# A change to a kernel

A Trainium2 kernel in raw Bass. Each change is traced through the code before it is run; then its result is given, and at the end why.

## The inputs

From the reference program:

~~~python
D_MODEL = 1024
BATCH = 1
SEQ = 256
DEPTH = 2
GRID_W = 64
CTX_LEN = 256
N_EVEN = (DEPTH + 1) // 2
N_ODD = DEPTH // 2
EPS = 1e-6
GLA_HEADS = 4
GLA_DK = D_MODEL // 16
GLA_DV = D_MODEL // 8
GLA_RANK = 16
GLA_TAU = 16.0
GLA_CHUNK = 64
ML_HEADS = 4
ML_D = D_MODEL // 8
ML_CONV = 3
ML_CHUNK = 64
D_INNER = 2 * D_MODEL
SSD_HEADDIM = 64
SSD_HEADS = D_INNER // SSD_HEADDIM
SSD_GROUPS = 4
SSD_HPG = SSD_HEADS // SSD_GROUPS
SSD_STATE = 128
SSD_CONV = 3
SSD_CHUNK = 128
D_FF = 2816
FFN_CONV = 3
GLA_QK = GLA_HEADS * GLA_DK
GLA_V = GLA_HEADS * GLA_DV
ML_W = ML_HEADS * ML_D
EVEN_SIZES = (GLA_QK, GLA_QK, GLA_V, GLA_V, ML_W, ML_W, ML_W, ML_W, 4 * ML_HEADS)
EVEN_IN = sum(EVEN_SIZES)
SSD_BC = SSD_GROUPS * SSD_STATE
SSD_CONV_CH = D_INNER + 2 * SSD_BC
ODD_SIZES = (D_INNER, SSD_CONV_CH, 2 * SSD_HEADS)
ODD_IN = sum(ODD_SIZES)
DEPTH_2 = 1
HEAD_DIM = 64
BRANCH_WIDTH = D_MODEL // 2
N_BRANCHES = 4
Q_BLOCK = 128
FOX_HEADS = BRANCH_WIDTH // HEAD_DIM
LRU_BLOCKS = 8
def setup_inputs(seed=0):
    out = dict(first_inputs(seed))
    for name, value in second_inputs(seed + 1).items():
        if name != "x":
            out[name + "_2"] = value
    return out
def setup_inputs(seed=0):
    import zlib
    import numpy as np
    out = dict(_drawn_inputs(seed))
    spreads = {}
    factors = {'norm_ffn_g': 2.996,
     'ffn_conv_b': 6.872,
     'gla_ab': 7.436,
     'ml_conv_b': 8.0,
     'gla_norm_g': 7.282,
     'ml_norm_g': 3.371,
     'ssd_conv_b': 6.172,
     'ssd_d': 6.419,
     'ssd_norm_g': 3.463,
     'b_forget_2': 21.368,
     'qn_a_2': 8.0,
     'kn_a_2': 8.0,
     'conv_b_2': 5.325,
     'b_rg_a_2': 180.331,
     'b_rg_x_2': 62.397,
     'qn_c_2': 8.0,
     'kn_c_2': 8.0,
     'cmp_pos_2': 29.034,
     'ln_v_g_2': 7.893,
     'b_spatial_2': 2.904}
    for name, (base, spread) in spreads.items():
        noise = np.random.default_rng([zlib.crc32(name.encode()), seed]).standard_normal(out[name].shape)
        drawn = base * np.exp(spread * noise) if base else spread * noise
        out[name] = jnp.asarray(drawn.astype(out[name].dtype))
    for name, factor in factors.items():
        out[name] = (out[name] * factor).astype(out[name].dtype)
    return out
~~~

## The kernel

This version passes the check below. Parts that the changes do not touch are left out, as marked.

~~~python
from contextlib import ExitStack, contextmanager
import numpy as np
import concourse.bass as bass
from concourse import mybir
F32 = mybir.dt.float32
F32R = mybir.dt.float32r
BF16 = mybir.dt.bfloat16
I32 = mybir.dt.int32
ALU = mybir.AluOpType
ACT = mybir.ActivationFunctionType
AX = mybir.AxisListType
P = 128
D = 1024
KD = D // P
CTX, LAT = 256, 256
T = CTX + LAT
# ... lines 17 to 27 left out
MH, MD = 4, 128
SH, SP, SN, SG = 32, 64, 128, 4
SI = SH * SP
KI = SI // P
HD = 64
NH = 8
# ... lines 34 to 41 left out
AHEAD = 1
# ... lines 43 to 71 left out
MOD_FIRST = 16
MOD_PE = 4
# ... lines 74 to 92 left out
COLUMNS = [
# ... lines 94 to 106 left out
class Count:
    def __init__(self, sem):
        self.sem, self.base, self.total = sem, 0, 0
    def up(self, n=1):
        self.total += n
        return self.sem, n
    def at(self, n):
        return self.sem, self.base + n
    def now(self):
        return self.sem, self.total
class Kit:
    def __init__(self, nc, ctx, dram):
        self.nc, self.dram = nc, dram
        self.scopes = [ctx]
        self.n_taken = 0
        def sb(name, shape, dtype=F32):
            return ctx.enter_context(nc.sbuf_tensor(name, shape, dtype))
# ... lines 124 to 128 left out
        self.cols = sb("columns", [P, N_COLS])
        self.mod = sb("modulation", [P, 2, 48, 2])
        self.ident = sb("identity", [P, P])
        self.ones = sb("ones", [P, P])
        self.tri_f = sb("tri_f", [P, P])
        self.tri_b = sb("tri_b", [P, P])
        self.small = sb("small", [P, 8])
        self.bank = ctx.enter_context(nc.psum_tensor("banks", [P, BANKS, 512], F32))
        def count(name):
            return Count(ctx.enter_context(nc.semaphore(name)))
        self.loaded = [count(f"weights_loaded{i}") for i in range(RING)]
        self.mod_done = count("modulation_steps")
        self.high_done = count("weights_high_done")
        self.low_done = count("weights_low_done")
        self.used = count("weights_used")
        self.done = count("products_done")
        self.cmp_loaded, self.rg_loaded = count("compression_loaded"), count("recurrence_loaded")
        self.spatial_loaded = count("spatial_loaded")
# ... lines 147 to 152 stand in the diff
        self.n_product_blocks, self.last_place = 0, MOD_FIRST
        self.pool = [count(f"stage_signal{i}") for i in range(80)]
        self.free = list(self.pool)
        self.issued = 0
    def col(self, name, i=0, n=1, rows=slice(0, P)):
        return self.cols[rows, COL[name] + i:COL[name] + i + n]
    def counts(self, n):
        return [self.free.pop() for _ in range(n)]
# ... lines 161 to 175 left out
    def take(self, *shape, dtype=F32):
        self.n_taken += 1
        t = self.scopes[-1].enter_context(self.nc.sbuf_tensor(f"m{self.n_taken}", [P, int(np.prod(shape))], dtype))
        names = "abcde"[:len(shape)]
        if len(shape) == 1:
            return t[:]
        return t[:].rearrange(f"p ({' '.join(names)}) -> p {' '.join(names)}", **dict(zip(names[1:], shape[1:])))
    def sum_squares(self, t0):
        return self.bank[:, BANKS - 1, 0:T - t0]
    def h_parts(self, width, k, a=0, b=None):
        b = width if b is None else b
        return self.h_hi[:, k * width + a:k * width + b], self.h_lo[:, k * width + a:k * width + b]
# ... lines 188 to 197 left out
class Link:
    def __init__(self, eng, step):
        self.eng, self.step = eng, step
    def __call__(self, ins):
        ins.then_inc(*self.step.up())
        self.eng.wait_ge(*self.step.now())
def rsqrt(act, link, out, total, eps, scale):
    link(act.activation(out, total, ACT.Ln, bias=eps, scale=scale))
    return act.activation(out, out, ACT.Exp, scale=-0.5)
# ... lines 207 to 210 left out
class Product:
    def __init__(self, out, tile, a, start, stop, ends, n=1, moving=False):
        self.out, self.tile, self.a, self.start, self.stop, self.ends = out, tile, a, start, stop, ends
        self.n, self.moving = n, moving
class Item:
    def __init__(self, products, empty, on="act", conv=None):
        self.products, self.empty, self.on, self.conv, self.of_posts, self.made = products, empty, on, conv, False, None
class Conv:
    def __init__(self, n, centre, bias, taps, finish, post=None):
        self.n, self.centre, self.bias, self.taps, self.finish, self.post = n, centre, bias, taps, finish, post
# ... lines 221 to 223 left out
def token_products(K, tile, width_h, tokens, width, cols=None):
# ... lines 225 to 233 left out
def run_products(K, rounds, mods=None, prepare=None, beside=None, banks=BANKS, acc_slots=8, fill=0, tail=0):
# ... lines 235 to 238 left out
def _run_products(K, rounds, mods, prepare, beside, banks, acc_slots, fill, tail):
    nc = K.nc
    free_act, free_dve, tapped, finished, multiplied, cast, posted, vector_step = K.counts(8)
# ... lines 242 to 244 left out
    rank, count = [], {"act": 0, "dve": 0}
# ... lines 246 to 285 left out
    ahead = parts_due(first + last_of[convs[-1]]) + AHEAD if convs and convs[-1] + 1 < len(items) else 0
# ... lines 287 to 291 left out
        K.release[PLACE[PRODUCT_BLOCKS[g]]] = K.low_done.now()
# ... lines 293 to 295 left out
    K.last_place = last_place
# ... lines 297 to 544 left out
    def __init__(self):
        self.open = {}
# ... lines 547 to 550 left out
    def gpsimd(self, pool):
        pass
# ... lines 553 to 568 left out
    def __init__(self, K, cond):
        self.K, self.cond = K, cond
        self.unread = K.take(D, dtype=BF16)
        self.turned = K.take(KD, 2)
        self.planned = K.mod_done.total
# ... lines 574 to 589 left out
        K, j = self.K, b - FIRST_TILE["mod0"] // TPB
# ... lines 591 to 597 left out
        K = self.K
# ... lines 599 to 607 left out
        K = self.K
# ... lines 609 to 613 left out
        K = self.K
# ... lines 615 to 647 left out
def residual_items(K, segment, nk, a, t0, gate, mixed=1):
    first, items = FIRST_TILE[segment], []
    for n in range(KD):
        def empty(dve, link, bank, n=n):
# ... lines 652 to 664 left out
    def __init__(self, K, t0, gain, shift_scale=None, rows=None, rstd=None, plain=None):
        self.rows, self.known, self.plain = rows, rstd, plain
        self.K, self.t0, self.gain, self.shift_scale, self.n = K, t0, gain, shift_scale, KD
    def take(self, rows):
        K, self.width = self.K, T - self.t0
        *self.place, self.rstd, amp = (self.rows or rows)[:KD + 2]
        if self.known is not None:
            self.rstd = self.known
        self.amp = amp[:, 0:2 * KD].rearrange("p (w k) -> p w k", k=KD)
        self.rooted, self.scaled, self.normed, self.whole, self.high, self.ready, self.scalar_step = K.counts(7)
        if self.plain is not None:
            self.rstd, amp = rows[0:2]
            self.amp = amp[:, 0:2 * KD].rearrange("p (w k) -> p w k", k=KD)
            self.place = [self.plain[:, k, :] for k in range(KD)]
        else:
            self.parts = [K.h_parts(self.width, k) for k in range(KD)]
# ... lines 681 to 683 left out
        K = self.K
# ... lines 685 to 689 left out
        K, t0 = self.K, self.t0
# ... lines 691 to 717 left out
        K = self.K
# ... lines 719 to 725 left out
        K = self.K
# ... lines 727 to 748 left out
class SumSquares(Beside):
    def __init__(self, K, t0, beside=True, first=0):
        Beside.__init__(self)
        self.first = first
        self.K, self.t0, self.beside = K, t0, beside
        self.squared, self.added, self.summed = K.counts(3)
        if not first:
            self.place([K.take(T - t0) for _ in range(3 if beside else 2)])
    def place(self, rows):
        self.sq, self.acc = rows[0:2], rows[-1]
# ... lines 759 to 770 left out
    def total(self, pe, squares, start, stop):
        return pe.matmul(self.K.sum_squares(self.t0), self.K.ones[:], squares, start=start, stop=stop)
# ... lines 773 to 779 left out
        self.before = emptied
# ... lines 781 to 797 left out
class GainedSums(SumSquares):
    def __init__(self, K, t0, first, gain):
        SumSquares.__init__(self, K, t0, True, first)
        self.gain = gain
# ... lines 802 to 804 left out
    def square(self, act, k, made):
        K, n = self.K, T - self.t0
        act.wait_ge(*made)
        if k >= 3:
            act.wait_ge(*self.added.at(k - 2))
        if k == 0:
            act.preload_act_table_set(LOG_EXP)
        out, x = self.acc if k == 0 else self.sq[k % 2], K.x[:, k, self.t0:T]
        act.activation(out[:, 0:n], x, ACT.Square)
        act.activation(out[:, n:2 * n], x, ACT.Square, scale=K.col(self.gain, k)).then_inc(*self.squared.up())
    def total(self, pe, squares, start, stop):
# ... lines 816 to 823 stand in the diff
        pass
    def scalar_first(self, act):
# ... lines 826 to 836 stand in the diff
            self.made_by(dve, i)
    def vector(self, dve):
        for i, (whole, hi, lo) in enumerate(self.pairs):
            self.made_by(dve, i + self.LEAD)
            dve.wait_ge(*self.high.at(i + 1))
            dve.tensor_tensor(lo, whole, hi.bitcast(F32), ALU.subtract).then_inc(*self.ready.up())
class NormaliseTwice(Normalise):
    def __init__(self, K, t0, first_gain, gain, rows, rstd):
        Normalise.__init__(self, K, t0, gain, None, rows)
        self.first_gain, self.first_rstd = first_gain, rstd
    def take(self, rows):
        K, n = self.K, T - self.t0
        *self.place, self.rstd, self.both = self.rows[:KD + 2]
        self.gains = K.take(KD)
        self.gained, self.logged, self.squared, self.summed = K.counts(4)
        self.rooted, self.normed, self.high, self.ready, self.scalar_step, self.vector_step = K.counts(6)
        self.parts = [K.h_parts(n, k) for k in range(KD)]
        self.sums = [K.bank[:, BANKS - 1, a * n:a * n + n] for a in range(2)]
    def scalar_first(self, act):
        K = self.K
        eps, link = K.small[:, 0:1], Link(act, self.scalar_step)
        link(act.activation(self.rstd, self.sums[0], ACT.Ln, bias=eps, scale=1.0 / D))
        act.activation(self.both, self.rstd, ACT.Exp, scale=-1.0).then_inc(*self.logged.up())
        act.activation(self.first_rstd, self.rstd, ACT.Exp, scale=-0.5)
        act.wait_ge(*self.squared.at(1))
        act.activation(self.both, self.both, ACT.Ln, bias=eps, scale=1.0 / D).then_inc(*self.gained.up())
        act.wait_ge(*self.summed.at(1))
        act.activation(self.rstd, self.rstd, ACT.Exp, scale=-0.5).then_inc(*self.rooted.up())
# ... lines 865 to 871 left out
        K, link = self.K, Link(dve, self.vector_step)
# ... lines 873 to 882 left out
def setup(K, modulator, f, a2):
    nc = K.nc
    filled, loads, tokens, ones, rooted = K.counts(5)
    sums = SumSquares(K, 0, False)
    on_tensor, blocks = blocks_of("mod0")[:MOD_PE], blocks_of("mod0")[MOD_PE:MOD_FIRST]
# ... lines 888 to 939 left out
    def __init__(self, hi, lo):
        self.hi, self.lo = hi, lo
# ... lines 942 to 947 left out
def feed_forward(K, layer, t0, mods=None):
# ... lines 949 to 980 left out
        parts = ending.of([(f[name][:, j, :], *K.h_parts(T, base + j))
                           for name, base in (("gg", 0), ("mq", 4)) for j in range(4)])
# ... lines 983 to 1002 left out
    def put(dest, func, scale=1.0, after=None):
# ... lines 1004 to 1017 left out
    for name, scale in (("gq", GK ** -0.5), ("gk", 1.0)):
# ... lines 1019 to 1039 left out
    rows = [f[name][:, j, :] for name in ("mq", "mk") for j in range(4)] + [f["lf"], f["li"]]
# ... lines 1041 to 1043 left out
class GlaSteps(Beside):
    BANK = 4
    DECAYS, DIAGONAL, LEVELS, SPACING = 6, 11, 13, 4
    SUMS, KEYS, STATES, OUTPUTS, END = 41, (44, 46), (48, 50, 52), (54, 56), 61
# ... lines 1048 to 1050 left out
        self.K, self.f, self.a2 = K, f, a2
# ... lines 1052 to 1063 left out
        self.on = table[:, 0:4 * T].rearrange("p (c v) -> p c v", v=GW)
# ... lines 1065 to 1071 left out
        self.pool_step, self.scalar_step, self.vector_step = K.counts(3)
# ... lines 1073 to 1091 left out
        link = Link(pool, self.pool_step)
# ... lines 1093 to 1096 left out
        ones = self.K.ones[:]
# ... lines 1098 to 1127 left out
        K, f, B = self.K, self.f, self.BANK
# ... lines 1129 to 1202 left out
        for half in range(2):
# ... lines 1204 to 1231 left out
        K, f, B = self.K, self.f, self.BANK
        link = Link(act, self.scalar_step)
# ... lines 1234 to 1240 left out
        link(act.activation(e, e, ACT.Exp, scale=-1.0))
        act.activation(e, e, ACT.Ln, bias=K.small[:, 1:2], scale=1.0).then_inc(*self.logged.up())
# ... lines 1243 to 1261 left out
        for half in range(2):
# ... lines 1263 to 1278 left out
        K, f, B = self.K, self.f, self.BANK
        link = Link(dve, self.vector_step)
# ... lines 1281 to 1360 left out
        for half in range(2):
# ... lines 1362 to 1369 left out
        on = self.on.rearrange("p c v -> p (c v)").rearrange("p (n e v) -> p e n v", e=2, v=GV)
# ... lines 1371 to 1386 left out
    R = 36
    def __init__(self, K, f, parts, gcol, ecol):
        self.K, self.parts, self.gcol, self.ecol = K, parts, gcol, ecol
        R = self.R
        self.li, self.lf = f["li"][0:R, :], f["lf"][0:R, :]
        (self.step_a, self.step_v, self.logged, self.cleared, self.ems, self.floored, self.turned,
         self.kept) = K.counts(8)
    def place(self, rows):
        self.e, self.run, self.em, self.peak = (r[0:self.R, :] for r in rows[0:4])
        self.ones, self.nothing = rows[4:6]
# ... lines 1397 to 1400 left out
        link, e = Link(act, self.step_a), self.e
        link(act.activation(e, self.lf, ACT.Abs))
        link(act.activation(e, e, ACT.Exp, scale=-1.0))
        act.activation(e, e, ACT.Ln, bias=self.K.small[0:self.R, 1:2], scale=1.0).then_inc(*self.logged.up())
# ... lines 1405 to 1411 left out
        link = Link(dve, self.step_v)
# ... lines 1413 to 1418 left out
        link = Link(dve, self.step_v)
# ... lines 1420 to 1426 left out
        act.activation(self.em, self.em, ACT.Exp, scale=-1.0).then_inc(*self.floored.up())
    def turn(self, pe, g_bank, e_bank):
        pe.wait_ge(*self.floored.at(1))
        R = self.R
# ... lines 1431 to 1438 left out
class MlstmEnding(Split):
    OUT, TURN = 5, (3, 4)
    def __init__(self, K, f, ecol):
        self.K, self.f, self.ecol = K, f, ecol
        self.hacc, self.den, self.squares = K.take(TT, GW), K.take(2, TT), K.take(TT, MD)
        self.ss, self.rt = K.take(MH, TT), K.take(MH, TT)
# ... lines 1445 to 1447 left out
    def take(self, rows):
        Split.take(self, rows)
        (self.divided, self.gated, self.squared, self.summed, self.rooted, self.scaled, self.turned, self.normed,
         self.vector_step, self.scalar_step) = self.K.counts(10)
# ... lines 1452 to 1456 left out
        K, i = self.K, k - 4
# ... lines 1458 to 1463 left out
        K = self.K
# ... lines 1465 to 1480 left out
        whole, hi, lo = self.pairs[k]
# ... lines 1482 to 1484 left out
        K = self.K
        h, d = u // 2, u % 2
        dn = self.den[:, u % 2, :]
        total = K.bank[:, self.OUT:self.OUT + 2, :].rearrange("p b (u x) -> p b u x", x=256)[:, :, :, MD]
# ... lines 1489 to 1502 left out
        link, h = Link(dve, self.vector_step), MH - 1
        head = self.head(h)
# ... lines 1505 to 1518 left out
def mlstm(K, f, parts, gcol, ecol, ending):
    nc = K.nc
    pick = K.take(64, dtype=F32R)
# ... lines 1522 to 1527 left out
     rooted, scaled, turned, normed, negated) = K.counts(19)
    PEAK, QK, OUT = (0, 7), 1, (3, 5)
# ... lines 1530 to 1536 left out
    with nc.Block() as block:
# ... lines 1538 to 1627 left out
            def total(h):
                if h < MH - 1:
                    dve.wait_ge(*squared.at(h + 1))
                dve.tensor_reduce(ss[:, h, :], squares, AX.X, ALU.add).then_inc(*summed.up())
# ... lines 1632 to 1650 left out
        def _(act):
# ... lines 1652 to 1659 left out
            def ease(u):
# ... lines 1661 to 1665 left out
                for s in range(TT):
                    ins = act.activation(W[:, u % NW, s, s * P:s * P + P], K.bank[:, PEAK[u % 2], s * P:s * P + P], ACT.Relu,
                                         bias=gcol[:, s, r:r + 1], scale=1.0)
                ins.then_inc(*eased.up())
            def exponential(u):
# ... lines 1671 to 1674 left out
                for s, ranges in mlstm_key_tiles(d):
                    for a, b in ranges:
                        for a, b in ((a, min(b, s)), (max(a, s + 1), b)):
                            if a < b:
                                act.activation(W[:, u % NW, s, a * P:b * P], K.bank[:, PEAK[u % 2], a * P:b * P], ACT.Exp,
                                               bias=raise_by[:, s, r:r + 1], scale=-1.0)
# ... lines 1681 to 1688 left out
            def root(h):
                act.wait_ge(*summed.at(h + 1))
                rsqrt(act, link, rt[:, h, :], ss[:, h, :], K.small[:, 0:1], 1.0 / MD).then_inc(*rooted.up())
# ... lines 1692 to 1717 left out
def log1p_small(link, dve, e, t, w, w2, part=(0, 1)):
# ... lines 1719 to 1734 left out
def odd_mixer(K, mods):
    modulator, blocks = mods
    late = MOD_ODD - MOD_DOWN
    with K.scope():
        zs, xl, xc = K.take(KI, LAT), K.take(KI, LAT), K.take(KI, CTX)
        bt, ct, dcol = K.take(SG, T), K.take(SG, LAT), K.take(4, 64)
        rows = K.take(LAT, dtype=F32R)
        state = xc.rearrange("p (g i) t -> p g (i t)", g=SG).rearrange("p g (d x) -> p g d x", d=2)
        with K.activations(KD * T):
            ssd_projection(K, zs, xl, xc, bt, ct, dcol, rows, state, (modulator, blocks[:late]))
# ... lines 1745 to 1751 stand in the diff
                         beside=SumSquares(K, CTX), banks=BANKS - 1, fill=8)
def ssd_projection(K, zs, xl, xc, bt, ct, dcol, rows, state, mods):
    tile = FIRST_TILE["ssd_in"]
    steps = SsdSteps(K, xc, bt, dcol, rows, state)
    rounds = [[Item(tile_products(tile, KD, lambda k: K.h_parts(T, k), T),
                    lambda act, bank: act.activation(steps.dt, bank[0:64, :], ACT.Identity,
                                                     bias=K.col("ssd_dt_b", rows=slice(0, 64)), scale=1.0))]]
    tile += KD
    for c in range(24):
# ... lines 1761 to 1766 left out
        conv = Conv(n, K.col("ssd_conv_w", 24 + c), K.col("ssd_conv_b", c),
                    conv_taps_1d(lambda tap, c=c: K.col("ssd_conv_w", tap * 24 + c), n // 256), finish)
        rounds.append([Item(tile_products(tile, KD, lambda k, n=n: K.h_parts(T, k, T - n, T), n), None, "act", conv)])
        tile += KD
    for c in range(KI):
        rounds.append([Item(tile_products(tile, KD, lambda k: K.h_parts(T, k, CTX, T), LAT),
                            lambda act, bank, c=c: act.activation(zs[:, c, :], bank[:, 0:LAT], ACT.Silu))])
# ... lines 1774 to 1780 stand in the diff
    DT, CHAIN, DECAYS, READY, TURN, COLUMNS, KEYS, GROUPS, SPACING = 6, 8, 27, 30, 34, 36, 48, 50, 4
    def __init__(self, K, xc, bt, dcol, rows, state):
        Beside.__init__(self)
        self.K, self.xc, self.bt, self.dcol, self.rows, self.state = K, xc, bt, dcol, rows, state
# ... lines 1785 to 1791 stand in the diff
    def borrow(self, rows, finished):
        self.finished = finished
    def steps(self, name, eng):
        return {"tensor": self.tensor_steps, "scalar": self.scalar_steps, "vector": self.vector_steps,
# ... lines 1796 to 1801 stand in the diff
        K, B = self.K, self.BANK
        yield self.TURN
# ... lines 1804 to 1808 left out
        mm.then_inc(*self.turned.up())
# ... lines 1810 to 1836 left out
    def scalar_steps(self, act):
# ... lines 1838 to 1844 left out
        act.activation(e, e, ACT.Exp, scale=-1.0).then_inc(*self.exped.up())
        yield self.DECAYS
        act.wait_ge(*self.summed.at(1))
        act.preload_act_table_set(LOG_EXP)
        act.activation(self.wend, self.wend, ACT.Exp, scale=-1.0)
# ... lines 1850 to 1855 stand in the diff
        act.activation(self.dcol.rearrange("p i h -> p (i h)"), K.bank[:, self.BANK, 0:4 * 64],
                       ACT.Copy).then_inc(*self.placed.up())
        yield self.KEYS + 1
# ... lines 1859 to 1862 left out
        for g in range(SG):
            yield self.group(g) + self.SPACING
            act.wait_ge(*self.states.at(g + 1))
            act.activation(self.state[:, g, :, :], K.bank[:, self.BANK + 2:self.BANK + 4, :],
                           ACT.Copy).then_inc(*self.kept.up())
    def vector_steps(self, dve):
        K = self.K
        e, t, w, w2, dt, cum, wend = self.e, self.t, self.w, self.w2, self.dt, self.cum, self.wend
        link = Link(dve, self.vector_step)
        for n in range(9):
# ... lines 1873 to 1886 left out
            if n == 8:
                dve.tensor_scalar(wend[0:32, :], cum[0:32, 0:CTX], cum[0:32, CTX - 1:CTX], None, ALU.subtract)
                dve.tensor_scalar(wend[32:64, :], cum[32:64, 0:CTX], cum[32:64, 0:1], None, ALU.subtract)
                dve.tensor_scalar(self.source, dt[:, CTX:T], 1e-37, None, ALU.max).then_inc(*self.summed.up())
        yield self.READY
        dve.wait_ge(*self.decayed.at(1))
# ... lines 1893 to 1900 stand in the diff
            if g:
                dve.wait_ge(*self.states.at(g))
# ... lines 1903 to 1907 left out
            ins.then_inc(*self.weighted.up())
SSD_BLOCKS = (((0, 0, True), (0, 1, False), (1, 1, True)), ((1, 0, False), (1, 1, True), (0, 0, True)))
# ... lines 1910 to 1935 stand in the diff
                mm.then_inc(*scored.up())
            def turn(g, s):
                if s:
                    pe.wait_ge(*kept.at(2 * g + 1))
                else:
                    pe.wait_ge(*masked.at(g + 1))
# ... lines 1942 to 1966 stand in the diff
            score(0)
            turn(0, 0)
            turn(0, 1)
            for i, (g, q, d) in enumerate(pairs):
                if i + 2 < n_pairs:
                    pe.wait_ge(*exped.at(i + 1))
                    spread(i + 2)
                c, at = 4 * g + q, i % PAIRS
                if d == 0 and c % 2 == 0 and c >= 4:
                    pe.wait_ge(*added.at(c - 2))
# ... lines 1977 to 1983 left out
                pe.wait_ge(*weighted.at(i + 1))
                if at == 0:
                    pe.wait_ge(*kept.at(2 * g + 2))
# ... lines 1987 to 1991 left out
                mm.then_inc(*used.up())
                if g + 1 < SG:
                    if at == 1:
                        score(g + 1)
                    if at == 3:
# ... lines 1997 to 2005 stand in the diff
            for i, (g, q, d) in enumerate(pairs):
                r = 32 * d + 8 * g + 2 * q
                if i >= NE:
                    sync.wait_ge(*scaled.at(i - NE + 1))
                sync.dma_start(entering[:, i % NE, :, :],
                               K.dram["entering"][r:r + 2].partition_broadcast(P)).then_inc(*landed[i % NE].up(16))
        @block.vector
        def _(dve):
            link = Link(dve, vector_step)
            def weigh(i):
                g, q, d = pairs[i]
                dve.wait_ge(*exped.at(i + 1))
                dve.wait_ge(*masked.at(g + 1))
                w = W[:, i % NW, :, :]
                dve.tensor_tensor(w, w, mid(cb[:, g % 2, d, :], 2), ALU.mult).then_inc(*weighted.up())
            def scale(i):
# ... lines 2022 to 2025 left out
                dve.tensor_tensor(read[:, i % 2, :, :], entering[:, i % NE, :, :],
                                  mid(ct[:, g, :], 2), ALU.mult).then_inc(*scaled.up())
            def mask(g):
                dve.wait_ge(*scored.at(g + 1))
                if g >= 2:
                    dve.wait_ge(*weighted.at(PAIRS * (g - 1)))
# ... lines 2032 to 2035 left out
                ins.then_inc(*masked.up())
            def add(n):
                dve.wait_ge(*used.at(4 * n + 4))
                for c in (2 * n, 2 * n + 1):
                    link(dve.scalar_tensor_tensor(xl[:, c, :], xl[:, c, :], K.col("ssd_d", c),
# ... lines 2041 to 2048 stand in the diff
                    ins = dve.tensor_scalar(ahead[:, d, e, :], tri[:], 1.0, FAR, ALU.subtract, ALU.mult)
            ins.then_inc(*picks.up())
            mask(0)
            scale(0)
            for i, (g, q, d) in enumerate(pairs):
                weigh(i)
                if i + 1 < n_pairs:
                    scale(i + 1)
                if i % PAIRS == 2 and g + 1 < SG:
# ... lines 2058 to 2063 stand in the diff
            def keep(g, s):
                act.wait_ge(*turned.at(2 * g + s + 1))
                if g >= 2:
                    act.wait_ge(*used.at(PAIRS * (g - 1)))
                act.activation(xt[:, g % 2, s, :], K.bank[:, SIDE, :], ACT.Copy).then_inc(*kept.up())
            def square(c):
                act.wait_ge(*added.at(c + 1))
                if c >= 8:
                    act.wait_ge(*summed.at(c // 4 - 1))
                act.activation(sq[:, c % 8, :], xl[:, c, :], ACT.Square).then_inc(*squared.up())
# ... lines 2074 to 2083 stand in the diff
                if i >= NW:
                    act.wait_ge(*used.at(i - NW + 1))
# ... lines 2086 to 2094 stand in the diff
                    keep(0, 0)
                    keep(0, 1)
                if g + 1 < SG and i % PAIRS == 4:
                    keep(g + 1, 0)
                if g + 1 < SG and i % PAIRS == 6:
                    keep(g + 1, 1)
# ... lines 2101 to 2115 stand in the diff
def hybrid_layer(K, out):
    with K.scope():
# ... lines 2118 to 2123 left out
class SideWeights:
    def __init__(self, K):
        self.K = K
        self.rg, self.spatial, self.spatial_b, self.ln = K.take(2, KB, P), K.take(8, P), K.take(P), K.take(BW)
# ... lines 2128 to 2133 left out
def project2(K, f):
# ... lines 2135 to 2147 left out
    for name, n, func in IN2:
        if name == "ud":
            def empty(act, bank):
                act.activation(f["fa"][32:56, :], bank[32:56, 0:LAT], ACT.Copy)
                return act.activation(f["fa"][0:8, :], bank[0:8, 0:LAT], ACT.Identity,
                                      bias=K.col("b_forget", rows=slice(0, 8)), scale=1.0)
# ... lines 2154 to 2168 left out
    rstd = K.take(LAT)
# ... lines 2170 to 2172 left out
class Scratch:
    def __init__(self, tiles):
        self.rest = tiles.rearrange("p a t -> p (a t)")
    def take(self, *shape):
        n = int(np.prod(shape))
        piece, self.rest = self.rest[:, 0:n], self.rest[:, n:]
        if len(shape) == 1:
            return piece
        names = [f"d{i}" for i in range(len(shape))]
        return piece.rearrange(f"p ({' '.join(names)}) -> p {' '.join(names)}", **dict(zip(names, shape)))
class HybridSteps(Beside):
    SIDE_BEGIN, SIDE_LOAD = 30, 18
    def __init__(self, K, f, item_of, rstd):
        Beside.__init__(self)
        self.K, self.rstd = K, rstd
        self.sparse = SparseSteps(K, f, item_of, Scratch(f["mg"][:, 0:24, :]))
        self.attention = AttentionSteps(K, f, item_of, self.sparse)
        self.side = SideBranches(K, f, SideWeights(K), [f[name] for name in ("ga", "gb", "gc", "gd")])
        self.f, self.item_of = f, item_of
    def sync(self, sync):
        self.sparse.sync(sync)
    def gpsimd(self, pool):
        self.sparse.gpsimd(pool)
# ... lines 2196 to 2227 left out
class AttentionSteps:
    BEGIN, SPACING = 58, 7
    SCORE, TURN, OUT = 4, 6, 7
    def __init__(self, K, f, item_of, sparse):
        self.K, self.f, self.item_of, self.sparse = K, f, item_of, sparse
        self.pairs = [(0, j) for j in range(KB)] + [(branch, j) for j in range(KB) for branch in (1, 2)]
        self.prob, self.turned_p = K.take(2, 3 * P), K.take(2, 3 * P)
        self.forgetting, self.selected = K.take(KB, LAT), K.take(KB, LAT)
        self.top, self.sums = K.take(2, LT, 2), K.take(2, LT, 2)
        self.ident, self.ahead = K.take(P, dtype=BF16), K.take(2, P, dtype=BF16)
        self.flat = self.ahead.rearrange("p b t -> p (b t)")
        (self.masks, self.scored, self.negated, self.exped, self.normed, self.turned, self.kept, self.used, self.stored,
         self.vector_step) = K.counts(10)
# ... lines 2241 to 2385 left out
class SparseSteps:
    SLOT = 32
    SETS = (("qc", "qn_c"), ("kd", "kn_c"), ("qa", "qn_a"), ("ka", "kn_a"))
    SQUARE, SUM, ROOT, SCALE, SPACING = 5, 7, 9, 11, 4
    SWAP, OWN, SWAPPED = 2, 3, 6
    HIDDEN, SILU, TURN_HIDDEN, KEEP_HIDDEN = (8, 9), 11, 12, 13
    KEYS, KEY_SQUARE, VALUES, KEY_SUM, KEY_ROOT, KEY_SCALE = 15, 16, 16, 18, 19, 21
    FORGET, FORGET_SUM, TURN_GATE, GATE, GATE_BANK = 23, 25, 24, 25, 3
    SCORES, SHIFT, EXP, WEIGH, TURN, KEEP = 22, 23, 24, 26, 27, 27
# ... lines 2395 to 2418 left out
    def gpsimd(self, pool):
        link = Link(pool, self.pool_step)
        link(pool.memset(self.head_ones, 0.0))
        for r in (slice(0, HD), slice(HD, P)):
            pool.memset(self.head_ones[r, r], 1.0).then_inc(*self.heads.up())
            pool.wait_ge(*self.heads.now())
        link(pool.memset(self.vblk, 0.0))
        link(pool.memset(self.prob, 0.0))
        link(pool.memset(self.mask, 1.0))
        for t in range(LT):
            pool.affine_select(out=self.mask[:, t, :], in_=self.mask[:, t, :], compare_op=ALU.is_ge, fill=0.0,
                               base=t * P - (CB - 1), pattern=[[-CS, NC]], channel_multiplier=1).then_inc(*self.masked.up())
            pool.wait_ge(*self.masked.now())
# ... lines 2432 to 2630 left out
class SideBranches:
    W, BANK = 4, 3
    CONV, GATES, SPACING = 1, 4, 4
    SOFTPLUS, CENTRE, SQUARE, MASK, NORM = 5, 6, 8, 10, 11
    DECAYS, EXPS, SQUARES, ROOT, INPUT, SCAN = 18, 19, 20, 21, 23, 24
    MIX, TAKE, MIX_SPACING = 20, 21, 3
    def __init__(self, K, f, side, scratch):
        self.K, self.f, self.side = K, f, side
        self.r, self.ig, self.m, self.a = scratch
        self.xc, self.halves = K.take(KB, LAT), K.take(2, KB)
        self.squares = self.a.rearrange("p a t -> p (a t)").rearrange("p (t w) -> p t w", t=LT)
        self.sp, self.mean, self.var = K.take(5, KB), K.take(LT), K.take(LT)
        (self.centred, self.conved, self.gated, self.sigmoided, self.absed, self.decays, self.exped, self.tanhed,
         self.scaled, self.rooted) = K.counts(10)
        self.middled, self.squared, self.deviated, self.normed, self.mixed, self.taken, self.scanned, self.halved = K.counts(8)
        self.vector_step, self.scalar_step = K.counts(2)
# ... lines 2647 to 2812 left out
    def __init__(self, K, out, first):
        Beside.__init__(self)
        self.K, self.out, self.first = K, out, first
        (self.stored,) = K.counts(1)
# ... lines 2817 to 2960 left out
def kernel(**inputs):
    import concourse.bacc as bacc
    from concourse.bass_utils import run_bass_kernel_spmd
# ... lines 2964 to 2969 stand in the diff
    r = run_bass_kernel_spmd(nc, [{"in_" + name: a for name, a in laid.items()}], core_ids=[0])
    y = r.results[0]["out"]
    return y.transpose(2, 1, 0).reshape(1, LAT, D)
~~~

## The check

Each version is built for the chip and then run in the instruction-level simulator with its race detector on. The run must end, and the outputs must be finite and agree with the reference within bounds. A version can fail by a data race, a semaphore race, a deadlock, NaN or inf, wrong values, a read of memory that it has not written, or a refusal by the build. The simulator fills memory that was never written with NaN and refuses most reads of bytes that still belong to an earlier tile. The race detector takes semaphore waits and drains, with what follows from them, as order. Queue order serves between TensorE's matmuls and transposes, except in the row-tile case below; on another engine it does not order a compute instruction's write after an earlier compute instruction's read, whatever the distance. It also counts as data races, when nothing orders them, two engines on one PSUM bank and 32-partition quadrant, reads included; two matmuls from different row tiles of one tiling mode into one bank and quadrant; and two Pool instructions in which different Q7 cores both read or both write the same 16 partitions, the cores being counted from each operand's start partition. A wait on an engine's compute instruction covers its earlier compute instructions. Most reads of SBUF or PSUM bytes last written under another tensor's name are refused, padding included.

## Change 1, to the kernel above

~~~diff
--- before.py
+++ after.py
@@ -147,6 +147,7 @@
         self.conds, self.silued = count("conditions_loaded"), count("conditions_ready")
         self.mod_summed = count("modulation_sums")
         self.entering_stored = count("entering_decays_stored")
+        self.latents_stored, self.latents_landed = count("latent_sums_stored"), count("latent_sums_landed")
         self.release = {}
         self.parts_ready = []
         self.parts_used = []
@@ -816,8 +817,8 @@
         return pe.matmul(self.K.bank[:, BANKS - 1, 0:2 * (T - self.t0)], self.K.ones[:], squares, start=start, stop=stop)
 class Split:
     LEAD = 3
-    def __init__(self, K, pairs, make=None):
-        self.K, self.pairs, self.make, self.n = K, pairs, make, len(pairs)
+    def __init__(self, K, pairs, make=None, whole=0):
+        self.K, self.pairs, self.make, self.n, self.whole = K, pairs, make, len(pairs), whole
     def take(self, rows):
         self.made, self.high, self.ready = self.K.counts(3)
     def tensor(self, pe, k):
@@ -826,11 +827,11 @@
         pass
     def scalar(self, act):
         for i, (whole, hi, _lo) in enumerate(self.pairs):
-            if self.make:
-                act.wait_ge(*self.made.at(i + 1))
+            if self.make and i >= self.whole:
+                act.wait_ge(*self.made.at(i - self.whole + 1))
             act.activation(hi, whole, ACT.Copy).then_inc(*self.high.up())
     def made_by(self, dve, i):
-        if self.make and i < self.n:
+        if self.make and self.whole <= i < self.n:
             self.make(dve, i).then_inc(*self.made.up())
     def vector_first(self, dve):
         for i in range(self.LEAD):
@@ -1745,7 +1746,7 @@
         with K.scope():
             normed = ssd_latent(K, xl, zs, bt, ct, dcol, rows, state)
         with K.activations(KI * LAT):
-            parts = Split(K, [(xl[:, c, :], *K.h_parts(LAT, c)) for c in range(KI)], normed)
+            parts = Split(K, [(xl[:, c, :], *K.h_parts(LAT, c)) for c in range(KI)], normed, NORMED)
             run_products(K, residual_items(K, "ssd_out", KI, lambda k: K.h_parts(LAT, k), CTX,
                                            lambda m, which: K.mod[:, 1, 16 + m, which:which + 1]),
                          (modulator, blocks[late:]), prepare=parts,
@@ -1774,7 +1775,7 @@
         tile += KD
     run_products(K, first_together(rounds), mods, prepare=Normalise(K, 0, "mix_g1", (1, 0, 8)), beside=steps, banks=4,
                  acc_slots=SSD_ACC, fill=16, tail=13)
-SSD_ACC = 6
+SSD_ACC, NORMED = 6, 8
 WEND, SOURCE = 0, 2
 class SsdSteps(Beside):
     BANK = 4
@@ -1785,7 +1786,7 @@
         self.R = R = slice(0, 64)
         self.dt, self.cum, self.e, self.t, self.w, self.w2 = (K.take(T)[R, :] for _ in range(6))
         self.wend, self.source, self.enter = (K.take(LAT)[R, :] for _ in range(3))
-        self.acol = K.take(2)[R, :]
+        self.acol, self.latent = K.take(2)[R, :], K.take(LAT)
         self.keys, self.wx = K.take(LT, SG, SN), K.take(2, LT, 512)
         (self.exped, self.summed, self.decayed, self.ready, self.turned, self.placed, self.keys_turned, self.keys_kept,
          self.x_turned, self.weighted, self.states, self.kept, self.scalar_step, self.vector_step) = K.counts(14)
@@ -1796,6 +1797,11 @@
                 "gpsimd": self.no_steps}[name](eng)
     def no_steps(self, eng):
         return iter(())
+    def gpsimd(self, pool):
+        K = self.K
+        pool.wait_ge(*K.latents_stored.now())
+        for e in range(2):
+            pool.dma_start(self.latent[64 * e:64 * e + 32, :], K.dram["latent"][e:64:2, :]).then_inc(*K.latents_landed.up(16))
     def group(self, g):
         return self.GROUPS + self.SPACING * g
     def tensor_steps(self, pe):
@@ -1850,6 +1856,7 @@
         act.activation(self.enter, self.cum[:, CTX:T], ACT.Exp)
         act.activation(self.source, self.source, ACT.Ln).then_inc(*self.decayed.up())
         act.wait_ge(*self.decayed.at(1))
+        act.dma_start(K.dram["latent"], self.cum[:, CTX:T]).then_inc(*K.latents_stored.up(16))
         act.dma_start(K.dram["entering"], self.enter).then_inc(*K.entering_stored.up(16))
         yield self.COLUMNS
         act.wait_ge(*self.turned.at(1))
@@ -1893,8 +1900,12 @@
         latent = cum[:, CTX:T]
         dve.tensor_tensor(wend, wend, dt[:, 0:CTX], ALU.mult)
         dve.tensor_tensor(self.source, self.source, latent, ALU.subtract).then_inc(*self.ready.up())
-        link(dve.tensor_copy(self.rows[0:64, :], latent))
-        dve.tensor_tensor(self.rows[64:P, :], latent, self.rows[0:64, :].bitcast(F32), ALU.subtract)
+        yield self.KEYS
+        dve.wait_ge(*K.latents_landed.at(32))
+        for e in range(2):
+            high, low = slice(64 * e, 64 * e + 32), slice(64 * e + 32, 64 * e + 64)
+            link(dve.tensor_copy(self.rows[high, :], self.latent[high, :]))
+            dve.tensor_tensor(self.rows[low, :], self.latent[high, :], self.rows[high, :].bitcast(F32), ALU.subtract)
         for g in range(SG):
             yield self.group(g) + 1
             dve.wait_ge(*self.x_turned.at(g + 1))
@@ -1910,26 +1921,26 @@
 def ssd_latent(K, xl, zs, bt, ct, dcol, rows, state):
     nc = K.nc
     NW, NE, PAIRS = 3, 4, 8
-    LONG, SHORT, OUT, SIDE = 0, 2, 5, 7
+    SPREAD, TOTAL, OUT, SIDE = 0, 4, 5, 7
     FAR = 1e30
     xt, cb = K.take(2, LT, 512), K.take(2, 2, 3 * P)
     W, read = K.take(NW, 2, 3 * P), K.take(2, 2, LAT)
-    sq, pick = K.take(8, LAT), K.take(64, dtype=F32R)
+    sq, pick = K.take(8, LAT), K.take(32, dtype=F32R)
     ident, ahead = K.take(P, dtype=BF16), K.take(2, 2, P, dtype=BF16)
     rstd = zs[:, 0:SG, :]
     entering, landed = K.take(NE, 2, LAT), K.counts(NE)
-    (spreads, exped, weighted, scaled, used, picks, scored, masked, turned, kept, added, squared, summed, logged,
-     vector_step) = K.counts(15)
+    (spreads, exped, weighted, scaled, used, picks, scored, masked, turned, kept, added, squared, summed, rooted,
+     scalar_step, vector_step) = K.counts(16)
     pairs = [(g, q, d) for g in range(SG) for q in range(4) for d in range(2)]
     n_pairs = len(pairs)
+    def normalise(dve, c):
+        return dve.scalar_tensor_tensor(xl[:, c, :], xl[:, c, :], K.col("ssd_norm", c), rstd[:, c // 4, :], ALU.mult, ALU.mult)
     with nc.Block() as block:
         @block.tensor
         def _(pe):
             def score(g):
                 if g:
                     pe.wait_ge(*kept.at(2 * g))
-                if g >= 3:
-                    pe.wait_ge(*logged.at(g - 2))
                 for s in range(LT):
                     mm = pe.matmul(K.bank[:, SIDE, s * LAT:s * LAT + LAT], bt[:, g, CTX + s * P:CTX + s * P + P], ct[:, g, :],
                                    start=True, stop=True)
@@ -1942,25 +1953,28 @@
                 for i in range(4):
                     mm = pe.transpose(K.bank[:, SIDE, i * P:i * P + P], xl[:, 4 * g + i, s * P:s * P + P], K.ident[:])
                 mm.then_inc(*turned.up())
-            def total(g):
-                pe.wait_ge(*kept.at(min(2 * g + 4, 2 * SG)))
-                pe.wait_ge(*squared.at(4 * g + 4))
-                for i in range(4):
-                    mm = pe.matmul(K.bank[:, SIDE, 0:LAT], K.ones[:], sq[:, 4 * (g % 2) + i, :], start=i == 0, stop=i == 3)
-                mm.then_inc(*summed.up())
+            def total(g, part):
+                if g and not part:
+                    pe.wait_ge(*rooted.at(g))
+                pe.wait_ge(*squared.at(4 * g + 2 * part + 2))
+                for i in (2 * part, 2 * part + 1):
+                    mm = pe.matmul(K.bank[:, TOTAL, 0:LAT], K.ones[:], sq[:, 4 * (g % 2) + i, :], start=i == 0, stop=i == 3)
+                if part:
+                    mm.then_inc(*summed.up())
             def spread(i):
                 g, q, d = pairs[i]
-                r = 32 * d + 8 * g + 2 * q
                 (sa, _ta, _da), _between, (sb, tb, _db) = SSD_BLOCKS[d]
-                long, short = K.bank[:, LONG + i % 2, :], K.bank[:, SHORT + i % 2, 0:2 * P]
+                head, halves = 16 * d + 4 * g + q, [slice(64 * e, 64 * e + 64) for e in range(2)]
+                banks = [K.bank[:, SPREAD + 2 * (i % 2) + e, :] for e in range(2)]
+                columns = [pick[half, head:head + 1].broadcast_to([64, P]) for half in halves]
                 for e in range(2):
-                    column = pick[:, r + e:r + e + 1].broadcast_to([P, P])
-                    pe.matmul(long[:, e * LAT:e * LAT + LAT], column, rows, start=e == 0, stop=False)
-                    pe.matmul(short[:, e * P:e * P + P], column, rows[:, tb * P:tb * P + P], start=e == 0, stop=False)
-                pe.matmul(long.rearrange("p (e t) -> p e t", e=2)[:, :, sa * P:sa * P + P], ident[:], ahead[:, d, :, :],
-                          start=False, stop=True)
-                pe.matmul(short, ident[:], ahead[:, d, :, :].rearrange("p e t -> p (e t)"), start=False,
-                          stop=True).then_inc(*spreads.up())
+                    pe.matmul(banks[e][:, 0:LAT], columns[e], rows[halves[e], :], start=True, stop=False)
+                for e in range(2):
+                    pe.matmul(banks[e][:, LAT:LAT + P], columns[e], rows[halves[e], tb * P:tb * P + P], start=False, stop=False)
+                for e in range(2):
+                    blocks = banks[e].rearrange("p (b t) -> p b t", t=P)[:, sa:3:2 - sa, :]
+                    mm = pe.matmul(blocks, ident[:], ahead[:, d, :, :], start=False, stop=True)
+                mm.then_inc(*spreads.up())
             pe.wait_ge(*picks.at(1))
             spread(0)
             spread(1)
@@ -1997,9 +2011,10 @@
                         turn(g + 1, 0)
                     if at == 5:
                         turn(g + 1, 1)
-                if at == 7 and g:
-                    total(g - 1)
-            total(SG - 1)
+                if g and at in (0, 4):
+                    total(g - 1, at // 4)
+            total(SG - 1, 0)
+            total(SG - 1, 1)
         @block.sync
         def _(sync):
             sync.wait_ge(*K.entering_stored.now())
@@ -2041,8 +2056,8 @@
                                                   K.bank[:, OUT + n % 2, (c % 2) * LAT:(c % 2) * LAT + LAT], ALU.mult,
                                                   ALU.add))
                     dve.tensor_tensor(xl[:, c, :], xl[:, c, :], zs[:, c, :], ALU.mult).then_inc(*added.up())
-            for rows_of in (slice(0, 64), slice(64, P)):
-                dve.tensor_copy(pick[rows_of, :], K.ident[rows_of, rows_of])
+            for a in range(0, P, 32):
+                dve.tensor_copy(pick[a:a + 32, :], K.ident[a:a + 32, a:a + 32])
             dve.tensor_copy(ident, K.ident[:])
             for d, tri in enumerate((K.tri_f, K.tri_b)):
                 for e in range(2):
@@ -2058,6 +2073,9 @@
                     mask(g + 1)
                 if i % 4 == 1 and i > 4:
                     add(i // 4 - 1)
+                if i >= n_pairs - NORMED:
+                    dve.wait_ge(*rooted.at(NORMED // 4))
+                    normalise(dve, i - n_pairs + NORMED)
             add(n_pairs // 4 - 1)
         @block.scalar
         def _(act):
@@ -2074,10 +2092,8 @@
             def root(g):
                 act.wait_ge(*summed.at(g + 1))
                 act.wait_ge(*added.at(4))
-                act.activation(rstd[:, g, :], K.bank[:, SIDE, 0:LAT], ACT.Ln, bias=K.small[:, 0:1],
-                               scale=1.0 / 512).then_inc(*logged.up())
-                act.wait_ge(*logged.at(g + 1))
-                act.activation(rstd[:, g, :], rstd[:, g, :], ACT.Exp, scale=-0.5)
+                rsqrt(act, Link(act, scalar_step), rstd[:, g, :], K.bank[:, TOTAL, 0:LAT], K.small[:, 0:1],
+                      1.0 / 512).then_inc(*rooted.up())
             act.preload_act_table_set(LOG_EXP)
             for i, (g, q, d) in enumerate(pairs):
                 act.wait_ge(*spreads.at(i + 1))
@@ -2086,9 +2102,10 @@
                 (sa, _ta, _da), _between, (sb, tb, _db) = SSD_BLOCKS[d]
                 for e in range(2):
                     w, r = W[:, i % NW, e, :], 32 * d + 8 * g + 2 * q + e
-                    act.activation(w[:, 0:LAT], K.bank[:, LONG + i % 2, e * LAT:e * LAT + LAT], ACT.Exp,
+                    spread = K.bank[:, SPREAD + 2 * (i % 2) + e, :]
+                    act.activation(w[:, 0:LAT], spread[:, 0:LAT], ACT.Exp,
                                    bias=dcol[:, SOURCE + sa, r:r + 1], scale=1.0)
-                    ins = act.activation(w[:, LAT:LAT + P], K.bank[:, SHORT + i % 2, e * P:e * P + P], ACT.Exp,
+                    ins = act.activation(w[:, LAT:LAT + P], spread[:, LAT:LAT + P], ACT.Exp,
                                          bias=dcol[:, SOURCE + sb, r:r + 1], scale=1.0)
                 ins.then_inc(*exped.up())
                 if i == 0:
@@ -2101,15 +2118,13 @@
                 if i % 4 == 2 and i > 4:
                     for c in (2 * (i // 4) - 2, 2 * (i // 4) - 1):
                         square(c)
-                if i % PAIRS == 0 and g >= 2:
-                    root(g - 2)
-            root(SG - 2)
+                if i % PAIRS == 7 and g:
+                    root(g - 1)
             for c in (4 * SG - 2, 4 * SG - 1):
                 square(c)
             root(SG - 1)
     K.stage_end()
-    return lambda dve, c: dve.scalar_tensor_tensor(xl[:, c, :], xl[:, c, :], K.col("ssd_norm", c), rstd[:, c // 4, :],
-                                                   ALU.mult, ALU.mult)
+    return normalise
 IN2 = [("kc", 1, "Copy"), ("vc", 1, "Copy"), ("qc", 4, "Copy"), ("kd", 4, "Copy"), ("qa", 4, "Copy"), ("ka", 4, "Copy"),
        ("xb", 4, "Copy"), ("ud", 4, "Gelu"), ("mg", 32, "Tanh"), ("ga", 4, "Silu"), ("gb", 4, "Silu"), ("gc", 4, "Silu"),
        ("gd", 4, "Silu")]
@@ -2964,6 +2979,7 @@
     laid = {name: np.ascontiguousarray(a) for name, a in lay_out({k: np.asarray(a) for k, a in inputs.items()}).items()}
     nc = bacc.Bacc("TRN2", target_bir_lowering=False, num_devices=1, dynamic_dma_scratch_size=1024)
     dram = {name: nc.dram_tensor("in_" + name, a.shape, F32, kind="ExternalInput").ap() for name, a in laid.items()}
+    dram["latent"] = nc.dram_tensor("latent", (64, LAT), F32, kind="Internal").ap()
     dram["entering"] = nc.dram_tensor("entering", (64, LAT), F32, kind="Internal").ap()
     out = nc.dram_tensor("out", (P, KD, LAT), F32, kind="ExternalOutput").ap()
     build(nc, dram, out)
~~~

### Trace

1. The hunks, in order.
   - Kit gains two named semaphores, `latents_stored` and `latents_landed`.
   - `Split` gains `whole`. The waits and makes on `made` cover pairs `whole` to n-1 only.
   - `odd_mixer` passes `NORMED`, which is 8.
   - `SsdSteps` gains `self.latent` ([128, 256] fp32, 1 KiB per partition) and a `gpsimd` method with two DMAs out of DRAM `latent`.
   - The scalar steps store `cum[:, CTX:T]` to DRAM `latent`.
   - The vector steps fill `rows` after `yield self.KEYS`, in a new layout.
   - `ssd_latent` uses banks 0-3 for spreads, 4 for totals, 5-6 for OUT and 7 for SIDE. `pick` shrinks to 32 columns, `rooted` replaces `logged`, and `scalar_step` is added.
   - `total` is split in two, `spread` is rewritten, and eight `normalise` calls move into the vector loop.
   - `root` moves to `i % PAIRS == 7`, and DRAM `latent` is declared.

2. Does the new row layout hold the right values? `K.dram["latent"][e:64:2, :]` puts latent row e+2h at partition 64e+h, for h from 0 to 31. `rows[high]` gets the rounded value at 64e+h and `rows[low]` the rest at 64e+32+h. `pick[a:a+32]` copies a 32x32 identity block for a = 0, 32, 64, 96, so `pick[half, head]` is one at 64e+head and 64e+32+head. With head = 16d+4g+q the source row is 32d+8g+2q+e, the `r` of the scalar loop. Pair 0 gives rows 0 and 1. The last pair (g=3, q=3, d=1) gives head 31 and rows 62 and 63. High and low parts are both summed.

3. Are the vector operands legal and ordered? The subtraction reads `self.latent[high]` and `self.rows[high]`, both from partition 64e, so both SBUF inputs start in one quadrant. `link` waits for the copy before the read of `rows[high]`. Partitions 32-63 and 96-127 of `latent` are never written, and nothing shown reads them. The last subtraction has no increment of its own, but later `weighted` increments on this engine and the end of the stage stand before the tensor engine uses `rows`.

4. Who orders the DRAM round trip? ACT has passed `summed.at(1)`, and DVE produced `cum` before that. The store increments `latents_stored` by 16. Pool waits, then issues two loads, each adding 16 to `latents_landed`. DVE waits for `at(32)`, the full count of both, so partial completions cannot meet it.

5. What value does `K.latents_stored.now()` give? `now()` returns the total at the moment the code is traced. The increment is traced in `scalar_steps`. If `gpsimd` is traced before the scalar program, the value is 0 and the load races the store. If after, it is 16. The order of the engine programs in `_run_products` stands in left-out lines 297 to 544. The existing `entering_stored.now()` is in a later block and says nothing here. The `steps` table lists tensor, scalar, vector, gpsimd, which only hints at the later order. This stays open.

6. Can the Pool wait block needed Pool work? `steps` gives Pool an empty iterator here, and no other Pool instruction of this stage is visible. Whether `_run_products` gives Pool other work after `beside.gpsimd` is in the left-out lines, so that too is unresolved.

7. Spread, pair 0: e=0 uses array rows 0-63 into bank 0 and e=1 uses rows 64-127 into bank 1. Do two row tiles meet in one bank? No: every 64-row matmul for e goes to `banks[e]`. Pair 1 uses banks 2 and 3, and pair 2 returns to 0 and 1 after `exped.at(1)`. The closing identity matmul has 128 rows, another tiling mode.

8. Do the accumulation flags work? `start=True` on columns 0-255 clears the written bits of the whole bank. The write to 256-383 then finds clear bits and overwrites, as the Trainium skill's PSUM page states. The identity matmul adds on blocks `sa:3:2 - sa`: for d=0, `0:3:2` gives blocks 0 and 2; for d=1, `1:3:1` gives 1 and 2. Two blocks match the [128, 2, 128] `ahead` operand, whose two e copies are equal. ACT reads 0-255 and 256-383, all written. `spreads` is incremented by the last matmul, and matmuls complete in program order.

9. Totals. PE runs `total(0,0)` at i=8, needing `squared` 2, which ACT gives at i=6. `total(0,1)` at i=12 needs 4, given at i=10. `root(0)` runs at ACT i=15. `total(1,0)` at i=16 waits for `rooted.at(1)`, while ACT i=15 needs `spreads` 16, issued by PE at i=13, and `used` 13. No cycle. In the middle, `total(1,1)` at i=20 needs 8, given at i=18, and `root(1)` runs at i=23. At the end, `total(2,1)` at i=28 needs 12, given at i=26; `root(2)` runs at i=31; `total(3,0)` needs `rooted` 3 and `squared` 14, and `total(3,1)` needs 16. `root(3)` closes.

10. Bank 4 has one writer, and its reader is covered by `rooted` before the next group starts. Matmuls to other banks inside its open group leave its bits alone.

11. Removing `logged` from `score` and the `kept` wait from `total` follows from totals leaving SIDE. On bank 7, `score` still waits `kept.at(2 * g)`, `turn(g,0)` waits `masked.at(g+1)` and `turn(g,1)` waits `kept.at(2g+1)`. Every SIDE reader is still covered.

12. `sq` slots: `square(8)` at i=22 waits `summed` 1, and `square(12)` at i=30 waits `summed` 2, given by PE i=20. Good.

13. Early normalisation: DVE i=24 waits `rooted.at(2)`, which follows ACT's squares 0-7. Those waited on `added` for the same columns. So the write of `xl[:, c, :]` comes after both its writer and its ACT reader, and PE's old transposes precede `used`. `i - 24` gives 0 to 7, needing only rstd slots 0 and 1. Can `root` damage `zs` still being read? `added.at(4)` covers zs 0-3.

14. `Split` with whole=8: ACT copies pairs 0-7 without waiting, and their data is from the finished block. DVE at i=5 calls `made_by(8)` before waiting `high.at(6)`, so ACT at i=8 finds `made` 1. The last is made at i=12, c=15. Eight makes meet eight waits.

15. `MlstmEnding` inherits from `Split`, and its visible constructor does not set `whole`; lines 1445 to 1447 are left out. With `make` unset, the short-circuit never reads `whole`. Undecided by printed lines, with nothing shown against it.

16. Space: `latent` adds 1 KiB per partition in the projection, and `pick` gives back 128 bytes later. The total cannot be formed.

17. Weighing: every visible count, bank and layout closes. The riskiest access is Pool's load of DRAM `latent`. The `latents_stored.now()` wait closes it if traced after the scalar program; otherwise nothing orders the load after the store. A Pool queue with work behind the wait that the store itself needs would hang instead. No printed line shows either fault, so the forecast is a pass with moderate confidence.

Verdict before the run: it passes the check (chance of passing: 60 in 100).

### Result

The version passed the check. It also gave the right result on a Trainium2 chip.

## Why change 1 passed

A near version failed with a data race:

~~~text
RaceCondition: Single-core race (core 0)
READ(m70) without proper synchronization with prior op WRITE(m70) that updates latent_sums_landed to 16, but this READ only waited on latent_sums_landed >= 0. The prior op is SDMA packets on SWDGE queue 0 (qPoolDynamic) engines 0,1,2,3,4,5,6,7,8,9,10,11,12,13,14,15 (#0 on engine 0).
Prior Instruction I-9494 :  PL DMACopy wait:S[latent_sums_stored]>=16 out=[dt.float32@m70_set:[[256, 32], [1, 256]]] in=[dt.float32@latent_set:[[512, 32], [1, 256]]] queue=qPoolDynamic mode=Copy oob_is_err=True cce_op=AluOpType.bypass single_packet=False ant_dge_precooked=False  update:S[latent_sums_landed]+=16
[cut]
~~~

From that version to this one:

~~~diff
--- before.py
+++ after.py
@@ -1902,5 +1902,5 @@
         dve.tensor_tensor(self.source, self.source, latent, ALU.subtract).then_inc(*self.ready.up())
         yield self.KEYS
-        dve.wait_ge(*K.latents_landed.now())
+        dve.wait_ge(*K.latents_landed.at(32))
         for e in range(2):
             high, low = slice(64 * e, 64 * e + 32), slice(64 * e + 32, 64 * e + 64)
~~~

The easiest place to break was the return of the latent sums from DRAM into `self.latent`, which the vector engine copies into `rows`. Two Pool loads fill it, each adding 16 to `latents_landed`.

`Count.now()` returns `self.total` at the moment the code is traced. In the near version `dve.wait_ge(*K.latents_landed.now())` became a wait for 0, as the message prints ("this READ only waited on latent_sums_landed >= 0"). So the vector step was traced before `gpsimd` had called `up(16)`. The read of `m70`, the tensor the Pool DMA writes and so `self.latent`, was then unordered with the first load.

This version waits with `at(32)`, `base + 32` with `base` 0, whatever the tracing order. The value 32 is needed: it is two loads of 16, and the Trainium skill's DMA page says only the full increment means all data has landed. A total of 32 can be reached only when both loads are complete.

The other `now()` is sound here. The message shows the Pool load with `wait:S[latent_sums_stored]>=16`, so the scalar step's store was traced before `gpsimd`, and the load waits for it. The deciding rule comes from the code of `Count` and from the message.

The trace in hindsight. The forecast was right. Step 4 decided it: two loads of 16 and a wait for the full 32. Step 5 left the value of `K.latents_stored.now()` open because the tracing order is in left-out lines; the near version's message settles it at 16. The pass closes step 6's doubt about Pool work behind the wait, step 15's about `MlstmEnding` and step 16's about space. Step 4 did not say why a fixed `at(32)` is needed where `now()` would give 0. Steps 5, 6, 15 and 16 rested on left-out lines, and step 17 carried their doubt into the forecast.

To carry over. When a change adds a semaphore wait built from a running total such as `now()`, check that every increment it must cover is traced before that line; where the waiting engine is traced first, as here, waiting for a fixed count of all the increments orders the read.
